# A change to a kernel

A Trainium2 kernel in Tile. Each change is traced through the code before it is run; then its result is given, and at the end why.

## The inputs

From the reference program:

~~~python
D_MODEL = 1024
BATCH = 1
SEQ = 1024
DEPTH = 1
N_HEADS = 8
N_KV_HEADS = 2
HEAD_DIM = 64
WINDOW = 128
BLOCK = 128
ATTN_Q = N_HEADS * HEAD_DIM
ATTN_KV = N_KV_HEADS * HEAD_DIM
N_BUCKETS = 32
MAX_EXACT = N_BUCKETS // 2
MAX_DISTANCE = 128
GM_WIDTH = 512
GM_GROUPS = 4
GM_GROUP_DIM = GM_WIDTH // GM_GROUPS
GM_CHUNK = 128
IN_WIDTH = ATTN_Q + 2 * ATTN_KV + 2 * GM_WIDTH + 2 * D_MODEL
N_GROUPS = 4
EXPERTS_PER_GROUP = 8
N_EXPERTS = N_GROUPS * EXPERTS_PER_GROUP
TOP_K = 2
D_EXPERT = 512
MOE_BLOCK = 128
EPS = 1e-6
NEG = -1e30
kernel_name = 'hybrid_swa_gmlp_hmoe_adaln'
_drawn_inputs = setup_inputs
def setup_inputs(seed: int = 0) -> dict:
    key = jax.random.key(seed)
    ks = jax.random.split(key, 26)
    def nrm(k, shape, scale):
        return jax.random.normal(k, shape, jnp.float32) * scale
    L = DEPTH
    return {
        'x': nrm(ks[0], (BATCH, SEQ, D_MODEL), 1.0),
        'c': nrm(ks[1], (BATCH, D_MODEL), 1.0),
        'positions': jnp.broadcast_to(jnp.arange(SEQ, dtype=jnp.int32), (BATCH, SEQ)),
        'rel_bias': nrm(ks[2], (N_BUCKETS, N_HEADS), 0.5),
        'w_ada': nrm(ks[3], (L, D_MODEL, 6 * D_MODEL), D_MODEL ** -0.5),
        'b_ada': nrm(ks[4], (L, 6 * D_MODEL), 0.02),
        'norm1_g': 1.0 + nrm(ks[5], (L, D_MODEL), 0.02),
        'w_in': nrm(ks[6], (L, D_MODEL, IN_WIDTH), D_MODEL ** -0.5),
        'sinks': nrm(ks[7], (L, N_HEADS), 0.5),
        'gm_ln_g': 1.0 + nrm(ks[8], (L, GM_WIDTH), 0.02),
        'gm_ln_b': nrm(ks[9], (L, GM_WIDTH), 0.02),
        'gm_w_s': nrm(ks[10], (L, GM_GROUPS, GM_CHUNK, GM_CHUNK), GM_CHUNK ** -0.5),
        'gm_b_s': 1.0 + nrm(ks[11], (L, GM_GROUPS, GM_CHUNK), 0.02),
        'p_a': nrm(ks[12], (L, ATTN_Q, D_MODEL), ATTN_Q ** -0.5),
        'p_b': nrm(ks[13], (L, GM_WIDTH, D_MODEL), GM_WIDTH ** -0.5),
        'w_o': nrm(ks[14], (L, D_MODEL, D_MODEL), D_MODEL ** -0.5),
        'norm2_g': 1.0 + nrm(ks[15], (L, D_MODEL), 0.02),
        'w_router_g': nrm(ks[16], (L, D_MODEL, N_GROUPS), D_MODEL ** -0.5),
        'b_router_g': nrm(ks[17], (L, N_GROUPS), 0.01),
        'w_router_e': nrm(ks[18], (L, D_MODEL, N_EXPERTS), D_MODEL ** -0.5),
        'b_router_e': nrm(ks[19], (L, N_EXPERTS), 0.01),
        'w_gate': nrm(ks[20], (L, N_EXPERTS, D_MODEL, D_EXPERT), D_MODEL ** -0.5),
        'w_up': nrm(ks[21], (L, N_EXPERTS, D_MODEL, D_EXPERT), D_MODEL ** -0.5),
        'w_down': nrm(ks[22], (L, N_EXPERTS, D_EXPERT, D_MODEL), D_EXPERT ** -0.5),
        'final_g': 1.0 + nrm(ks[23], (D_MODEL,), 0.02),
    }
def setup_inputs(seed=0):
    import zlib
    import numpy as np
    out = dict(_drawn_inputs(seed))
    spreads = {}
    factors = {'sinks': 37.422,
     'gm_ln_g': 54.196,
     'gm_ln_b': 47.918,
     'gm_b_s': 33.557,
     'b_router_g': 52.989,
     'b_router_e': 23.293,
     'final_g': 25.107,
     'rel_bias': 4.708,
     'norm2_g': 7.633}
    for name, (base, spread) in spreads.items():
        noise = np.random.default_rng([zlib.crc32(name.encode()), seed]).standard_normal(out[name].shape)
        drawn = base * np.exp(spread * noise) if base else spread * noise
        out[name] = jnp.asarray(drawn.astype(out[name].dtype))
    for name, factor in factors.items():
        out[name] = (out[name] * factor).astype(out[name].dtype)
    return out
~~~

## The kernel

This version passes the check below. Parts that the changes do not touch are left out, as marked.

~~~python
import math
from contextlib import ExitStack
import numpy as np
import concourse.bass as bass
import concourse.tile as tile
from concourse import mybir
from concourse.bass import ds
from concourse._compat import with_exitstack
F32 = mybir.dt.float32
F32R = mybir.dt.float32r
BF16 = mybir.dt.bfloat16
I32 = mybir.dt.int32
# ... lines 13 to 16 left out
P = 128
# ... lines 18 to 53 left out
class Jobs:
    def __init__(self, ahead):
        self.jobs, self.ahead = [], ahead
# ... lines 57 to 59 left out
    def hook(self, i, fn):
        self.jobs[i][2].append(fn)
# ... lines 62 to 73 left out
def block_kernel(ctx: ExitStack, tc: tile.TileContext, x, c, positions, rel_bias, w_ada, b_ada,
# ... lines 75 to 80 left out
    PE, DVE, ACT, POOL, SP = nc.tensor, nc.vector, nc.scalar, nc.gpsimd, nc.sync
    def f(ap):
        return ap.bitcast(F32)
    keep = ctx.enter_context(tc.tile_pool(name="keep", bufs=1))
# ... lines 85 to 88 left out
    def nm(s):
        uid[0] += 1
        return f"{s}_{uid[0]}"
    def bigt(shape, dt=F32):
        return big.tile([P] + shape, dt, name=nm("big"), tag="big")
    def bank(shape=(512,)):
        return psum.tile([P] + list(shape), F32, name=nm("ps"), tag="ps")
# ... lines 96 to 98 left out
        PE.matmul(ps, lh, rh, start=start, stop=False)
        PE.matmul(ps, lh, rl, start=False, stop=False)
        PE.matmul(ps, ll, rh, start=False, stop=stop)
# ... lines 102 to 173 left out
    ones_b = keep.tile([P, P], BF16, name="ones_b")
    DVE.memset(ones_b, 1.0)
# ... lines 176 to 209 left out
    jobs = Jobs(3)
# ... lines 211 to 261 left out
    def bias_fast():
# ... lines 263 to 265 left out
        while i < 256:
# ... lines 267 to 270 left out
            POOL.tensor_copy(rt[:, :, i:i + n], rb[:, b, :].unsqueeze(2).to_broadcast([P, 8, n]))
# ... lines 272 to 345 left out
    RW = {}
    def rows_load(which):
        for i in which:
# ... lines 349 to 351 left out
            RW[i] = t
# ... lines 353 to 401 left out
        ps = bank()
# ... lines 403 to 406 left out
        ps = xps.pop((h, k))
        ht = sm.tile([P, HT], F32, name=nm("ht"), tag="ht")
        ACT.activation(ht, ps, AF.Identity, bias=sh1c[:, k:k + 1], scale=Gc[:, k:k + 1])
# ... lines 410 to 428 left out
        ps = bank((2, 2))
# ... lines 430 to 503 left out
        ps = bank((4, P))
# ... lines 505 to 569 left out
        ps = bank()
# ... lines 571 to 591 left out
    def gv_jobs(h, pi, ri):
        banks = []
        for kk in range(0, 8, 2):
# ... lines 595 to 597 left out
            def mm(kk=kk, slot=slot):
                hi, lo = slot["p"]
                if not banks:
                    banks.extend(bank() for _ in range(4))
# ... lines 602 to 627 left out
        ps = bank((4, P))
# ... lines 629 to 632 left out
    def gm_sv(h, g):
        u, v = UV[h]
        bsr = R["bs"]
        ps = bank((4, P))
# ... lines 637 to 639 left out
        DVE.scalar_tensor_tensor(t, ps, lngc[:, g:g + 1], bsr[:, g].unsqueeze(1).to_broadcast([P, 4, P]),
# ... lines 641 to 644 left out
    def m_alloc(h):
        M[h] = [bigt([2, 8, 256], F32R) for _ in range(2)]
# ... lines 647 to 702 left out
    def x1_part(t, n, ps):
        sl = slice(512 * n, 512 * n + 512)
        tm = sm.tile([P, 512], F32, name=nm("ht"), tag="ht")
        DVE.tensor_tensor(tm, ps, RW[0][:, sl], op=OP.mult)
# ... lines 707 to 710 left out
    def r_setup():
        ps = bank()
# ... lines 713 to 715 left out
        DVE.tensor_tensor(wr, wr, g2c.unsqueeze(2).to_broadcast([P, 8, 40]), op=OP.mult)
    def r_tr(t, n):
        if n == 0:
            R["T", t] = xw.tile([P, 8, P], F32, name=nm("h2T"), tag="xw")
        ps = bank((4, P))
        for k in range(4):
            PE.transpose(ps[:, k], X1[t][:, (4 * n + k) * P:(4 * n + k + 1) * P], ident)
        ACT.copy(R["T", t][:, 4 * n:4 * n + 4], ps)
    def r_pre(t, n):
# ... lines 725 to 727 left out
        POOL.tensor_tensor(R["h", t][:, sl], X1[t][:, sl], RW[2][:, sl], op=OP.mult)
# ... lines 729 to 733 left out
    def r_logit(t):
        h2T = R.pop(("T", t))
        ps = bank()
# ... lines 737 to 747 left out
        DVE.scalar_tensor_tensor(le, pen.unsqueeze(2).to_broadcast([P, 4, 8]), NEG,
# ... lines 749 to 754 left out
        DVE.tensor_tensor(oh, iota_u.unsqueeze(1).to_broadcast([P, 2, NE]),
                          ei[:, 0:2].unsqueeze(2).to_broadcast([P, 2, NE]), op=OP.is_equal)
# ... lines 757 to 760 left out
    def r_rank(t):
        oh, Mb = R.pop(("oh", t))
        ps = bank()
        PE.matmul(ps[:, 0:NE], ones_b[0:1, :], ebase, start=True, stop=False)
        if t:
            PE.matmul(ps[:, 0:NE], ones_b, cum[:, t % 2], start=False, stop=False)
# ... lines 767 to 780 left out
    def r_store(t):
        h2, x1, ss = R.pop(("h", t)), X1[t], R["rs", t]
        rows = slice(t * P, t * P + P)
        DVE.scalar_tensor_tensor(h2, h2, ss, RW[1], op0=OP.mult, op1=OP.add)
        R["h2d"] = POOL.dma_start(h2d[rows, :], h2)
        POOL.dma_start(zd[rows, :], x1)
    def one_hots(A, C, t, cols):
        A_, n = iota_i.unsqueeze(1).to_broadcast([P, 2, P]), C.shape[2]
        DVE.tensor_tensor(A, A_, rc[:, t, 0].unsqueeze(2).to_broadcast([P, 2, P]), op=OP.is_equal)
        DVE.tensor_tensor(C, cols.unsqueeze(1).to_broadcast([P, 2, n]),
                          rc[:, t, 1].unsqueeze(2).to_broadcast([P, 2, n]), op=OP.is_equal)
# ... lines 792 to 795 left out
    def tab_tok(t):
        if t == 0:
            R["tab"] = bank()
        ps = R["tab"]
# ... lines 800 to 802 left out
        DVE.tensor_tensor(V, C.unsqueeze(2).to_broadcast([P, 2, 3, 8]),
                          tid4[:, t].unsqueeze(1).to_broadcast([P, 2, 3, 8]), op=OP.mult)
# ... lines 805 to 819 left out
    def gm_weights():
# ... lines 821 to 823 left out
        DVE.tensor_tensor(ws, ws, msk.unsqueeze(1).to_broadcast([P, 4, P]), op=OP.mult)
    def gm_trans():
        ws = R["ws"]
        ps = bank((4, P))
# ... lines 828 to 830 left out
    def start():
# ... lines 832 to 843 left out
        def mm(i, j):
            hi, lo = pieces[i, j]
            if len(qbanks) < 2 * j + 2:
                qbanks.extend(bank() for _ in range(2))
# ... lines 848 to 853 left out
        def keep_busy(n):
            for _ in range(n):
                PE.matmul(busy, ones_b, wide, start=True, stop=True)
# ... lines 857 to 892 left out
    def q_jobs(h):
# ... lines 894 to 897 left out
        else:
            for kq in range(4):
                ri = ring.add(w_quarter(kq))
                for i in range(2):
# ... lines 902 to 904 left out
                    def mm(i=i, kq=kq, slot=slot):
                        hi, lo = slot["p"]
                        if not qbanks:
                            qbanks.extend(bank() for _ in range(4))
# ... lines 909 to 1002 left out
    def wo_stream(h):
# ... lines 1004 to 1010 left out
        for n in range(2):
            banks = []
            for kh in range(2):
# ... lines 1014 to 1017 left out
                for kk in range(4):
# ... lines 1019 to 1021 left out
                    def mm(kh=kh, kk=kk, slot=slot, banks=banks):
                        hi, lo = slot["p"]
                        if not banks:
                            banks.extend(bank() for _ in range(4))
# ... lines 1026 to 1055 left out
                q = (1 if n == P else 2) if h == 0 or (h == 2) == (n < P) else 0
                steps.append(lambda j=j, h=h, q=q: DVE.tensor_scalar(
                    tid4[:, :, h, j], tid1[:, 0:1].to_broadcast([P, 8]), float(q), -1.0 if q > 1 and not h else 0.0,
                    op0=OP.mult, op1=OP.add))
                steps.append(lambda j=j, h=h, q=q: DVE.tensor_scalar(
                    tid4[:, :, h, 4 + j], thi, float(q), None, op0=OP.mult))
        for j in range(2):
            steps.append(lambda j=j: DVE.tensor_scalar(prow_i[:, j:j + 1], prow_i[:, j:j + 1], 5 + j, None,
                                                       op0=OP.arith_shift_right))
        for g in range(4):
            for r in range(7):
                for b, n in enumerate(PLAN[g][r]):
                    at = NE + more.index((g, r)) if b else 4 + 7 * g + r
                    if n < P and (b or r == 0 or PLAN[g][r - 1] != (n,)):
                        e = r + 1
                        while not b and e < 7 and PLAN[g][e] == (n,):
                            e += 1
                        col = slice(at, at + e - r)
                        steps += small(col, n)
        for j, n in enumerate(FIRST_ROWS):
            if n < P:
                steps += small(slice(j, j + 1), n)
        return steps
    R["later"] = blk_consts()
    wi = wo_stream(0)
    def next_x():
        load_x(1)
        for i in range(4):
            x_sq(1, i)
        x_norm(1, 0, 4)
        hT_alloc(1)
    jobs.hook(wi[0], next_x)
    for k in range(8):
        jobs.hook(wi[4 + k], lambda k=k: (hT_pe(1, k), hT_ev(1, k)))
    jobs.hook(wi[-1], lambda: attn_alloc(1))
    q0 = len(jobs.jobs)
    half(1)
    for t in range(4):
        both = lambda fn: lambda t: (fn(t, 0), fn(t, 1))
        for d, fn in ((0, both(r_pre)), (0, r_sq), (0, both(r_tr)), (1, r_store), (2, r_logit), (4, r_rank)):
            jobs.hook(q0 + 2 * t + d, lambda fn=fn, t=t: fn(t))
    jobs.hook(q0 + 6, lambda: (uv_alloc(1), y_alloc(1)))
    def x1_load():
        t = bigt([4, D])
        for i in range(4):
            SP.dma_start(t[:, i], x[HT + i * P:HT + i * P + P, :])
            X1[4 + i] = t[:, i]
    jobs.hook(len(jobs.jobs) - 1, lambda: (x1_load(), rows_load((0, 1, 2))))
    def wo_pass(n, tiles, skew=0):
        banks, slots, js = {}, [{} for _ in range(8)], []
        def part(tt, k):
            if k == 0:
                banks[tt] = bank()
            hi, lo = slots[k]["p"]
            mm3(banks[tt], *m_of(1, tt, k), hi, lo, k == 0, k == 7)
        for k in range(8 + skew):
            if k % 4 == 0 and k < 8:
                ri = ring.add(w_ow(n, k // 4))
            def split(k=k, ri=ri):
                slots[k]["p"] = split_piece(ring.get(ri)[:, k % 4])
            def mm(k=k):
                for tt in tiles:
                    j = k - (skew if tt == tiles[-1] else 0)
                    if 0 <= j < 8:
                        part(tt, j)
            js.append(jobs.add(split if k < 8 else None, mm))
        for tt in tiles:
            def done(tt=tt):
                x1_part(4 + tt, n, banks[tt])
                if n == 1:
                    r_pre(4 + tt, 1)
                    r_sq(4 + tt)
            jobs.hook(js[-1] if tt == tiles[-1] else js[7], done)
        return js
    w0 = wo_pass(0, (0, 1, 2, 3))
    w1 = wo_pass(1, (0, 1))
    w2 = wo_pass(1, (2, 3), 2)
    for i, js in ((4, w1), (5, w1), (6, w2), (7, w2)):
        j = {4: 1, 5: 3, 6: 4, 7: 6}[i]
        jobs.hook(js[j], lambda i=i: (r_pre(i, 0), r_tr(i, 0)))
# ... lines 1136 to 1144 stand in the diff
        jobs.hook(j, lambda i=i: ring2.upto(i))
    ring2 = Ring(7)
    jobs2 = Jobs(2)
    units, group, rows_of = [], {}, {}
    def slot(g, r):
        return 4 + 7 * g + r
    for j in range(4):
        units.append([j])
        group[j], rows_of[j] = j, FIRST_ROWS[j]
    for i in range(7):
        for g in range(4):
            r = TURNS[g][i]
            blocks = [slot(g, r)] + [NE + j for j, x_ in enumerate(more) if x_ == (g, r)]
            units.append(blocks)
            for c, n in zip(blocks, PLAN[g][r]):
                group[c], rows_of[c] = g, n
    flat = [c for u in units for c in u]
    ends = flat[-4:]
    regs = {}
    def expert_reg(c, eng):
        if (c, eng) not in regs:
            regs[c, eng] = eng.value_load(ord_i[0:1, c:c + 1], min_val=0, max_val=NE - 1)
        return regs[c, eng]
    IDX, WGT = {}, {}
    late = {}
    def parts_of(src):
        return src.rearrange("(h p j) n -> p h (j n)", h=2, p=P)
    def w2_load(c, w, down, parts=1, eng=SP):
        def load():
            t = bigt([4, D] if down else [8, FE])
            th = t.rearrange("p (h j) n -> p h (j n)", h=2)
            if late:
                src = parts_of(w[8 * FIRST[c]])
                for i in range(2):
                    if late["stage"] == 0 and i == 1:
                        gather(flat[0])
                    with tc.issue_after(R["gather" if late["stage"] or i else "h2d"].ins):
                        POOL.dma_start(th[:, i], src[:, i])
                if not late["stage"]:
                    gather(flat[1])
                late["stage"] += 1
                return t
            src = w[ds(expert_reg(c, eng), 1)].rearrange("a k n -> (a k) n") if c >= 4 else w[8 * FIRST[c]]
            src = parts_of(src)
            if parts == 1:
                eng.dma_start(th, src)
            else:
                n = th.shape[2] * 2 // parts
                for h in range(2):
                    for k in range(0, th.shape[2], n):
                        eng.dma_start(th[:, h, k:k + n], src[:, h, k:k + n])
            return t
        return load
    XG, XT, AT, PS = {}, {}, {}, {}
    def parts(i):
        return P // rows_of.get(i, P)
    def x_rows(i):
        q = min(parts(i), 2)
        return q, P if i in range(4) else q * rows_of.get(i, P)
    def in_parts(ap, q):
        return ap if q == 1 else ap.rearrange("t (h n) -> (t h) n", h=q)
    def fetch(t, src, idx, q=1, n=P):
        return POOL.indirect_dma_start(out=t[0:n, 0:D // q], out_offset=None, in_=in_parts(src, q),
                                       in_offset=bass.IndirectOffsetOnAxis(ap=idx[0:n], axis=0),
                                       bounds_check=src.shape[0] * q - 1, oob_is_err=False)
    def put(dst, idx, t, q=1, **kw):
        return POOL.indirect_dma_start(out=in_parts(dst, q), out_offset=bass.IndirectOffsetOnAxis(ap=idx, axis=0),
                                       in_=t[:, 0:D // q], in_offset=None, bounds_check=dst.shape[0] * q - 1,
                                       oob_is_err=False, **kw)
    def gather(i, idx=None):
        t = wk.tile([P, D], F32, name=nm("xg"), tag="xg")
        R["gather"] = fetch(t, h2d, IDX[i][0] if idx is None else idx, *x_rows(i))
        XG[i] = t
    Z, YL, adds = {}, {}, []
    def z_get(i):
        with tc.issue_after(R["gather"].ins):
            g_ = fetch(Z[i], zd, IDX[i][1], parts(i))
        for j, other in adds:
            if j >= 4 and group[j] != group[i]:
                tc.declare_no_dep(g_.ins, other.ins, reason="a token's two experts are of one group")
# ... lines 1225 to 1327 left out
        ps = bank((4, P))
# ... lines 1329 to 1341 left out
        ps = PS.pop((i, "d"))
# ... lines 1343 to 1358 left out
    def each(fn, cs_):
        for c in cs_:
            fn(c)
    def ahead(i):
        def fn():
# ... lines 1364 to 1367 left out
        return fn
# ... lines 1369 to 1439 left out
    def order_list():
        b3_ = wk.tile([P, FE], F32, name=nm("sl"), tag="sl")
        pc_ = bank()
        PE.matmul(pc_[:, 0:NE], ones_b, cum[:, 0], start=True, stop=True)
# ... lines 1444 to 1449 left out
        DVE.tensor_tensor(b3, key.unsqueeze(2).to_broadcast([P, 4, 8, 8]), key.unsqueeze(3).to_broadcast([P, 4, 8, 8]),
                          op=OP.is_gt)
        DVE.tensor_reduce(r8, b3, axis=AX.X, op=OP.add)
        DVE.tensor_tensor(sel, fl(top).unsqueeze(1).to_broadcast([P, 4, 4]), top.to_broadcast([P, 4, 4]), op=OP.is_gt)
        DVE.tensor_reduce(rank, sel, axis=AX.X, op=OP.add)
        DVE.tensor_tensor(sel, gid.unsqueeze(2).to_broadcast([P, 4, 4]),
                          fl(rank).unsqueeze(1).to_broadcast([P, 4, 4]), op=OP.is_equal)
        DVE.tensor_tensor(b3, place.unsqueeze(1).unsqueeze(3).to_broadcast([P, 4, 8, 8]),
                          r8.unsqueeze(2).to_broadcast([P, 4, 8, 8]), op=OP.is_equal)
        DVE.tensor_tensor(b3, b3, eid.unsqueeze(2).to_broadcast([P, 4, 8, 8]), op=OP.mult)
        DVE.tensor_reduce(S, b3, axis=AX.X, op=OP.add)
        DVE.tensor_tensor(b4, sel.unsqueeze(2).to_broadcast([P, 4, 8, 4]),
                          S.rearrange("p g l -> p l g").unsqueeze(1).to_broadcast([P, 4, 8, 4]), op=OP.mult)
# ... lines 1463 to 1469 left out
        DVE.tensor_tensor(b4, rank.unsqueeze(3).to_broadcast([P, 4, 8, 4]),
                          gid.unsqueeze(1).unsqueeze(1).to_broadcast([P, 4, 8, 4]), op=OP.is_equal)
        DVE.tensor_tensor(b4, b4, room.rearrange("p g r -> p r g").unsqueeze(1).to_broadcast([P, 4, 8, 4]), op=OP.mult)
        DVE.tensor_reduce(at, b4, axis=AX.X, op=OP.add)
        DVE.tensor_tensor(b3, place.unsqueeze(1).unsqueeze(1).to_broadcast([P, 4, 8, 8]),
                          r8.unsqueeze(3).to_broadcast([P, 4, 8, 8]), op=OP.is_equal)
        DVE.tensor_tensor(b3, b3, at.unsqueeze(2).to_broadcast([P, 4, 8, 8]), op=OP.mult)
# ... lines 1477 to 1481 left out
    def left():
        pc_ = bank()
        PE.matmul(pc_[:, 0:NE], ones_b, cum[:, 0], start=True, stop=True)
# ... lines 1485 to 1500 left out
    def visits():
        e_ = wk.tile([P, D], F32, name=nm("y"), tag="y")[:, 0:16 * NT].rearrange("p (t k c) -> p t k c", t=8, k=2)
        DVE.tensor_tensor(e_, rc[:, :, 1].unsqueeze(3).to_broadcast([P, 8, 2, NT]),
                          cols.unsqueeze(1).unsqueeze(1).to_broadcast([P, 8, 2, NT]), op=OP.is_equal)
        DVE.tensor_tensor(e_, e_, blk[:, 1].unsqueeze(1).unsqueeze(1).to_broadcast([P, 8, 2, NT]), op=OP.mult)
        DVE.tensor_reduce(inm, e_, axis=AX.X, op=OP.add)
        DVE.tensor_tensor(inm, inm, rc[:, :, 0], op=OP.is_gt)
        DVE.tensor_copy(pay, tid1.unsqueeze(2).to_broadcast([P, 8, 2]))
    def table(t, cols, n):
        if t == 0:
            R["rest"] = bank()
        ps = R["rest"][:, 0:2 * n]
# ... lines 1513 to 1516 left out
        POOL.tensor_tensor(V[:, :, 0], C, wts[:, t].unsqueeze(2).to_broadcast([P, 2, n]), op=OP.mult)
        POOL.tensor_tensor(V[:, :, 1], C, pay[:, t].unsqueeze(2).to_broadcast([P, 2, n]), op=OP.mult)
# ... lines 1519 to 1528 left out
        ps = R["rest"][:, 0:2 * NT].rearrange("p (a n) -> p a n", a=2)
# ... lines 1530 to 1596 left out
        ps = bank()
# ... lines 1598 to 1647 left out
    with tc.If(nover > 0):
# ... lines 1649 to 1676 left out
        DVE.tensor_tensor(pay, tid1.unsqueeze(2).to_broadcast([P, 8, 2]), off, op=OP.mult)
# ... lines 1678 to 1751 left out
~~~

## The check

Each version is built for the chip and then run in the instruction-level simulator with its race detector on. The run must end, and the outputs must be finite and agree with the reference within bounds. A version can fail by a data race, a semaphore race, a deadlock, NaN or inf, wrong values, a read of memory that it has not written, or a refusal by the build. The simulator fills memory that was never written with NaN and refuses most reads of bytes that still belong to an earlier tile. Tile gives a tile its slot at its first write; tiles of one tag take their slots in the order in which the code first writes them, while other ready work may be reordered; a deadlock over slots is found when the kernel is built.

## Change 1, to the kernel above

~~~diff
--- before.py
+++ after.py
@@ -1136,9 +1136,16 @@
     for i, at in ((4, (1, 2, 4, 5, 7)), (5, (2, 3, 5, 6, 8))):
         for j, fn in zip(at, (lambda t: r_tr(t, 1), r_logit, r_rank, tab_tok, r_store)):
             jobs.hook(w2[j], lambda fn=fn, i=i: fn(i))
-    for fn in (lambda t: r_tr(t, 1), r_store, r_logit, r_rank, tab_tok):
+    def idle(n):
+        ps = bank()
+        for _ in range(n):
+            PE.matmul(ps, ones_b, RW[1][:, 0:256].bitcast(BF16), start=True, stop=True)
+    for fn, n in ((lambda t: r_tr(t, 1), 4), (r_store, 0), (r_logit, 4), (r_rank, 6), (tab_tok, 0)):
         for i in (6, 7):
             jobs.hook(w2[-1], lambda fn=fn, i=i: fn(i))
+        if n:
+            jobs.hook(w2[-1], lambda n=n: idle(n))
+    jobs.hook(w2[-1], lambda: idle(14))
     for t in range(4):
         jobs.hook(w0[1 + t], lambda t=t: tab_tok(t))
     for i, j in enumerate((w0[0], w0[3], w0[6], w1[3], w2[0])):
~~~

### Trace

1. The diff, in order.
 - Added `idle(n)`: one `bank()` tile (tag `ps`, `[P,512]` F32, 2 KiB per partition) and n matmuls with `ones_b` and `RW[1][:, 0:256].bitcast(BF16)`.
 - The hook loop on `w2[-1]` now carries counts 4, 0, 4, 6, 0. The old helper calls stay, and `idle` is appended after each helper's pair i = 6, 7 if n > 0.
 - A last `idle(14)` goes on `w2[-1]`. No SBUF tile or explicit semaphore is added.

2. Order of the hooks. `w2 = wo_pass(1, (2, 3), 2)` has `range(10)` jobs, so `w2[-1]` is `w2[9]`. `done` for tile 3 is hooked on `js[-1]` inside `wo_pass`, before these hooks. The sequence is: done(3), r_tr(6,1), r_tr(7,1), idle(4), r_store 6 and 7, r_logit 6 and 7, idle(4), r_rank 6 and 7, idle(6), tab_tok 6 and 7, idle(14). Late binding is not a problem: `lambda n=n: idle(n)` fixes n, giving 28 matmuls in all. The helper chain per tile keeps its order.

3. Are the operands legal? 256 fp32 elements are 1024 bytes, or 512 bf16 elements at 2 bytes each. `ones_b` is `[P,P]` BF16, so K = 128 and M = 128; the output is `[128,512]` F32, 2048 bytes, exactly one bank. The Trainium skill's PSUM page allows one matmul output of at most one bank with fp32 out. Shape and memory are legal.

4. Can the extra banks deadlock? Four idle tiles are created, each first written by its own first matmul. `R["tab"]` is taken in `tab_tok(0)` on `w0[1]` and stays open through `tab_tok(7)`. The `w2` pass opens two accumulation banks, for tiles 2 and 3. Their `x1_part` readers are traced in `done` before the first idle. An idle tile has no reader, so its last accessor is its last matmul and its release needs nothing later. No idle tile needs the release of the one long-held bank. No circular wait appears in the printed lines.

5. Can idle clear the table's written-bits? `start=True` clears bits over the output's bank and quadrants. `ps` in idle is a fresh tile of a whole bank, and a live `R["tab"]` owns another. The table's partial sum is not touched; a repeated start within one idle tile merely overwrites it.

6. Who writes `RW[1]`? `rows_load((0, 1, 2))` is hooked on the last job before `wo_pass` adds jobs, and `RW[i] = t` records it. `r_store` for tiles 4 to 7 reads `RW[1][...]` as its additive row: `DVE.scalar_tensor_tensor(h2, h2, ss, RW[1], ...)`. So it is written before idle(4), and it stays live for the idle reads traced later. Tile orders the load before them. No race or unwritten read arises. The load's body is left out.

7. What numbers does the bitcast give? `RW[1]` is used as an fp32 row added to the normalized rows. Each fp32 word, viewed as two bf16 values, gives its upper half (an ordinary value) and its lower half (low mantissa bits 15 to 0). In the lower half, bits 14 to 7 become an exponent. For an arithmetic result those bits are effectively arbitrary. Exponent 255, meaning NaN or inf, has chance 1/256 per word, so about one of 256 words is expected to have it.

8. Does a finite low half also overflow? The row is evidently broadcast over partitions, being added to `[P, D]` rows, so a column of the product is 128 times its value. With a biased exponent of 248 or more, the value is at least 2^121, and 128 times that is at least 2^128, beyond fp32. Exponents 248 to 255 are 8 of 256, or 1/32 per word. The chance that all 256 words avoid them is (31/32)^256, about 0.0003. Thus the first idle matmul almost certainly writes NaN or inf to PSUM, provided the row retains its fp32 low bits; its producer is left out.

9. Does the value reach an output? No reader of an idle `ps` is present. A later holder of the bank whose first matmul uses start overwrites, because `first_mm` overwrites instead of adding. A partial-width holder reads its own columns. Output values are thus expected to remain unchanged. What remains is the non-finite value on the way, at the reinterpreted operand or at the matmul result. `keep_busy` uses `wide`, a separate operand whose contents are in omitted lines, so it gives no cover for these bits.

10. Weighing. Banks, ordering and shapes close. The remaining fault is met at the first idle matmul: fp32 low halves taken as bf16 produce NaN or inf in PSUM on every schedule. Its effect rests on finiteness being checked on intermediate values, since nothing consumes it. The forecast is a stop for a non-finite value, with a pass as the alternative.

Verdict before the run: it produces NaN or inf (chance of passing: 38 in 100).

### Result

The version produced NaN or inf.

~~~text
NonfiniteError: rb_984_6670 has 128 nan elements, 0.1953125%
~~~

## Trying a fix

Step 7 found it. In the message, 128 elements at 0.1953125% make 65,536, or `[128, 512]`: one NaN column over all partitions, in the bitcast view or its product. `idle` has to stream finite bf16 numbers; `ones_b`, a live memset tile, supplies them.

~~~diff
--- before.py
+++ after.py
@@ -1138,7 +1138,8 @@
             jobs.hook(w2[j], lambda fn=fn, i=i: fn(i))
     def idle(n):
-        ps = bank()
+        ps = bank((4, P))
         for _ in range(n):
-            PE.matmul(ps, ones_b, RW[1][:, 0:256].bitcast(BF16), start=True, stop=True)
+            for k in range(4):
+                PE.matmul(ps[:, k], ones_b, ones_b, start=True, stop=True)
     for fn, n in ((lambda t: r_tr(t, 1), 4), (r_store, 0), (r_logit, 4), (r_rank, 6), (tab_tok, 0)):
         for i in (6, 7):
~~~

Every product is now 128 ones summed, so 128.0, and no fp32 word is reinterpreted. Each old matmul of 512 columns becomes four of 128 in the same bank, which keeps the total of streamed columns. `ones_b` is still read by `order_list`, so it stays live. The bank count is unchanged. The remaining risk is a fault that the early stop hid, such as slot order among the unread banks or a second non-finite value. Chance of passing: 90 in 100.

The patched version passed the check.

The run confirms that `idle` with finite operands passes; the patched version was not run on a chip. The patch cures the fault and keeps the filler, but 28 matmuls become 112 shorter ones. The cause's "one NaN column over all partitions" is one reading: 128 NaN of 65,536 could also be scattered over the view, since 32,768 words at 1 in 256 give that count too. Of its "bitcast view or its product", the message points to the view: it names `rb_984_6670`, while `bank()` names its tiles `ps_...`, and 65,536 elements is the size of the bf16 view of `RW[1]`. The line that names the row's tile is left out.

## Why change 1 failed

The rule that decides is the check's own: outputs must be finite, and the message shows that it also refuses a non-finite value on the way, here in the operand that the idle matmul reads, though its product goes nowhere. Before the change, the printed lines read `RW[1]` only as fp32, where its low mantissa bits do no harm.

Only the checker objects. No line reads the idle `ps`, and by the Trainium skill's PSUM page a later `first_mm` matmul overwrites rather than adds.

The trace in hindsight. The forecast was right. Step 7 decided it, and it holds. Step 10 looks for the refused value in PSUM, but the name in the message points to the operand. The recount agrees: 4 + 4 + 6 + 14 is 28 matmuls, 256 words give 512 bf16 values, 8 of 256 exponents is 1/32, and (31/32)^256 is about 0.0003. The result settles that finiteness is checked on the way to the outputs, but not step 10's doubt about a value nobody consumes, since the matmul reads its operand. It is consistent with step 8's guess that the row is the same on all partitions, which would make 128 NaN one column of the view, but the count alone does not prove it. Steps 6 to 8 rested on the left-out body of `rows_load` and the unseen producer of the row. Step 8's overflow route is not shown by the message, which counts only NaN. The patched version's pass fits steps 4 and 5: with the same number of banks and the same `start=True`, no slot deadlock or lost table sum appeared.

To carry over. Where an added filler matmul reinterprets fp32 data as bf16, check what the low 16 bits can encode: an exponent of all ones is NaN or inf, and this check stopped on NaN in such a view though nothing reads the product.
